# A change to a kernel

A Trainium2 kernel in raw Bass for eight cores. Each change is traced through the code before it is run; then its result is given, and at the end why.

## The inputs

From the reference program:

~~~python
D_MODEL = 1024
BATCH = 8
SEQ = 2048
DEPTH = 2
DEC_BATCH = 128
DEC_SEQ = 4
N_AB = (DEPTH + 1) // 2
N_C = DEPTH // 2
CHUNK = 64
EPS = 1e-6
D_FF = 2816
HGRN_HEADS = 4
HGRN_HEAD_DIM = 128
HGRN_WIDTH = HGRN_HEADS * HGRN_HEAD_DIM
SSM_HEADS = 8
SSM_HEAD_DIM = 64
SSM_INNER = SSM_HEADS * SSM_HEAD_DIM
SSM_GROUPS = 2
SSM_STATE = 128
CONV_W = 4
CONV_DIM = SSM_INNER + 2 * SSM_GROUPS * SSM_STATE
AB_PROJ = 4 * HGRN_WIDTH + SSM_INNER + CONV_DIM + SSM_HEADS
AB_SPLITS = (HGRN_WIDTH, 2 * HGRN_WIDTH, 3 * HGRN_WIDTH, 4 * HGRN_WIDTH,
             4 * HGRN_WIDTH + SSM_INNER, 4 * HGRN_WIDTH + SSM_INNER + CONV_DIM)
AB_WIDTH = HGRN_WIDTH + SSM_INNER
GLA_HEADS = 4
GLA_HEAD_K = 128
GLA_HEAD_V = 256
GLA_KEY = GLA_HEADS * GLA_HEAD_K
GLA_VAL = GLA_HEADS * GLA_HEAD_V
GK_RANK = 16
GK_NORMALIZER = 16.0
GLA_PROJ = 2 * GLA_KEY + 2 * GLA_VAL + GK_RANK
GLA_SPLITS = (GLA_KEY, 2 * GLA_KEY, 2 * GLA_KEY + GLA_VAL, 2 * GLA_KEY + 2 * GLA_VAL)
def setup_inputs(seed: int = 0) -> dict:
    key = jax.random.key(seed)
    keys = list(jax.random.split(key, 29))
    def normal(i, shape, scale):
        return jax.random.normal(keys[i], shape, jnp.float32) * scale
    def gain(i, shape):
        return 1.0 + normal(i, shape, 0.02)
    dt0 = jnp.exp(jax.random.uniform(keys[20], (N_AB, SSM_HEADS), jnp.float32,
                                     minval=math.log(1e-3), maxval=math.log(1e-1)))
    return {
        "x_prompt": normal(0, (BATCH, SEQ, D_MODEL), 1.0),
        "x_sample": normal(1, (DEC_BATCH, DEC_SEQ, D_MODEL), 1.0),
        "state_hgrn": normal(2, (N_AB, DEC_BATCH, HGRN_HEADS, HGRN_HEAD_DIM, HGRN_HEAD_DIM), 0.5),
        "state_ssm": normal(3, (N_AB, DEC_BATCH, SSM_HEADS, SSM_HEAD_DIM, SSM_STATE), 0.5),
        "state_conv": normal(4, (N_AB, DEC_BATCH, CONV_W - 1, CONV_DIM), 1.0),
        "state_gla": normal(5, (N_C, DEC_BATCH, GLA_HEADS, GLA_HEAD_K, GLA_HEAD_V), 1.0),
        "norm_ffn1": gain(6, (DEPTH, D_MODEL)),
        "norm_mix": gain(7, (DEPTH, D_MODEL)),
        "norm_ffn2": gain(8, (DEPTH, D_MODEL)),
        "norm_final": gain(9, (D_MODEL,)),
        "ffn1_w_in": normal(10, (DEPTH, D_MODEL, 2 * D_FF), D_MODEL ** -0.5),
        "ffn1_w_out": normal(11, (DEPTH, D_FF, D_MODEL), D_FF ** -0.5),
        "ffn2_w_in": normal(12, (DEPTH, D_MODEL, 2 * D_FF), D_MODEL ** -0.5),
        "ffn2_w_out": normal(13, (DEPTH, D_FF, D_MODEL), D_FF ** -0.5),
        "ab_w_in": normal(14, (N_AB, D_MODEL, AB_PROJ), D_MODEL ** -0.5),
        "ab_w_out": normal(15, (N_AB, AB_WIDTH, D_MODEL), AB_WIDTH ** -0.5),
        "hgrn_lb_logits": normal(16, (N_AB + 1, HGRN_WIDTH), 0.1),
        "hgrn_norm": gain(17, (N_AB, HGRN_HEAD_DIM)),
        "ssm_conv_w": normal(18, (N_AB, CONV_W, CONV_DIM), CONV_W ** -0.5),
        "ssm_conv_b": normal(19, (N_AB, CONV_DIM), 0.02),
        "ssm_dt_bias": dt0 + jnp.log(-jnp.expm1(-dt0)),
        "ssm_a_log": jnp.log(jax.random.uniform(keys[21], (N_AB, SSM_HEADS), jnp.float32, minval=1.0, maxval=16.0)),
        "ssm_d": gain(22, (N_AB, SSM_HEADS)),
        "ssm_norm": gain(23, (N_AB, SSM_INNER)),
        "gla_w_in": normal(24, (N_C, D_MODEL, GLA_PROJ), D_MODEL ** -0.5),
        "gla_w_gk": normal(25, (N_C, GK_RANK, GLA_KEY), GK_RANK ** -0.5),
        "gla_b_gk": normal(26, (N_C, GLA_KEY), 0.1),
        "gla_norm": gain(27, (N_C, GLA_HEAD_V)),
        "gla_w_out": normal(28, (N_C, GLA_VAL, D_MODEL), GLA_VAL ** -0.5),
    }
~~~

## The kernel

This version passes the check below. Parts that the changes do not touch are left out, as marked.

~~~python
import contextlib
import math
import numpy as np
import ml_dtypes
import concourse.bass as bass
import concourse.mybir as mybir
from concourse.bass_utils import run_bass_kernel_spmd
F32 = mybir.dt.float32
BF16 = mybir.dt.bfloat16
AF = mybir.ActivationFunctionType
ALU = mybir.AluOpType
N_CORES = 8
D = 1024
DFF = 2816
SEQ = 2048
NT = 17
TTOK = 2112
# ... lines 18 to 26 left out
    def n(self, it, name):
        return it * len(self.names) + self.names.index(name) + 1
    def at(self, it, name):
        self.count += 1
        assert self.count == self.n(it, name), (self.count, it, name)
        return self.s
# ... lines 33 to 53 left out
HS_A = "q g f1 f2 f3 lf v eg en ee kt " + " ".join("c%d" % i for i in range(16)) + " o sq l e"
GS_P = "g0 g1 q k z v kt sc " + " ".join("i%d" % i for i in range(16)) + " " + " ".join("u%d" % i for i in range(16)) + " sq0 sq1"
GS_D = "q z t lf gg qd ki gs ke sm " + " ".join(("w%d " % (i // 4) if i % 4 == 0 else "") + "s%d" % i for i in range(16)) + " rs on0 on1 oa0 oa1"
GS_A = "g0 g1 k z1 z2 v eg en ee kt " + " ".join("c%d" % i for i in range(16)) + " o sq0 sq1 l e"
# ... lines 58 to 61 left out
MTS_D = ("d1 d2 da ee xd xe cm g0 m0 w0 g1 m1 w1 et " + " ".join("z%d k%d x%d n%d0 n%d1 n%d2 n%d3" % ((i,) * 7) for i in range(16))
# ... lines 63 to 78 stand in the diff
        return nc.dram_tensor(name, list(shape), dt, kind="ExternalInput").ap()
    def dout(name, shape):
        return nc.dram_tensor(name, list(shape), F32, kind="ExternalOutput").ap()
    xp = din("xp", [SEQ, D])
    xs = din("xs", [64, D])
    norm_ffn1 = din("norm_ffn1", [2, D])
    norm_mix = din("norm_mix", [2, D])
    norm_ffn2 = din("norm_ffn2", [2, D])
    norm_final = din("norm_final", [D])
# ... lines 88 to 125 left out
    cvp = dout("cvp", [3, 1024])
# ... lines 127 to 133 stand in the diff
            return st.enter_context(nc.sbuf_tensor(name, list(shape), dt))
        def sem(name):
            return st.enter_context(nc.semaphore(name))
        def steps(name, names):
            return Steps(sem(name), names)
        X = sb("X", [128, NT, D])
        hT = sb("hT", [128, 8, TTOK], BF16)
        aT = sb("aT", [128, 11, TTOK], BF16)
        Wo = sb("Wo", [128, 11, D], BF16)
# ... lines 143 to 163 left out
        PS = [st.enter_context(nc.psum_tensor("ps%d" % i, [128, 512], F32)) for i in range(8)]
        PB = [p[:].bitcast(BF16) for p in PS]
        aTf = aT[:].rearrange("p a b -> p (a b)").bitcast(F32)
# ... lines 167 to 213 left out
        Xf = X[:].rearrange("p t d -> p (t d)")
        Xb = Xf.bitcast(BF16)
        aTb = aT[:].rearrange("p a b -> p (a b)")
# ... lines 217 to 220 left out
        SSB, RSB = [tiny[:, 12 + 2 * i:14 + 2 * i] for i in range(2)], [tiny[:, 16 + 2 * i:18 + 2 * i] for i in range(2)]
# ... lines 222 to 245 stand in the diff
        Vp = [Wob[:, 6144 + 512 * i:6656 + 512 * i].rearrange("p (t v) -> p t v", t=4) for i in range(2)]
# ... lines 247 to 249 left out
        XDp, XEp, ONp = Wob[:, 9728:10240], Wob[:, 10240:10752], Wob[:, 10752:11264]
        WS = [sg[c // 4][:, (c % 4) * 128:(c % 4) * 128 + 128] for c in range(7)]
# ... lines 252 to 258 stand in the diff
        ld_s0, ld_cs0 = sem("ld_s0"), sem("ld_cs0")
        ld_sn = [sem("ld_sn%d" % i) for i in range(2)]
        st_out, st_s0 = sem("st_out"), sem("st_s0")
        st_sn = [sem("st_sn%d" % i) for i in range(2)]
# ... lines 263 to 269 left out
        xu = steps("xu", "m")
# ... lines 271 to 273 left out
        hqP, hqA, hqD = steps("hqP", "q va vb"), steps("hqA", "q va ga vb gb"), steps("hqD", "q ga gb")
        hgD, hgA = steps("hgD", "sc qd ki de"), steps("hgA", "eg en")
        hcP, hcA = steps("hcP", "kt sc oi u0 u1 o"), steps("hcA", "kt b0 b1 b2 b3 b4 b5 b6 b7")
        hcD = steps("hcD", "sm w0 w1 w2 w3 w4 w5 w6 w7")
        hoA, hoG, hoD, hoP = steps("hoA", "sq"), steps("hoG", "ms pw gr"), steps("hoD", "rd on"), steps("hoP", "t")
# ... lines 279 to 281 left out
        dtP, dtA, dtD = steps("dtP", "p tr"), steps("dtA", "e ln tk ec"), steps("dtD", "a c0 c1 c2 c3")
        tbP, tbA = steps("tbP", "bt cb yi yx u"), steps("tbA", "bt ex msb")
        tbD, tbG = steps("tbD", "mn xd de cm m0 m1 y1 y2 p q"), steps("tbG", "sb xe y3")
# ... lines 285 to 353 left out
        XU = {"f0": 0, "m0": 68, "f1": 70, "f2": 138, "m1": 206, "f3": 240, "end": 308}
# ... lines 355 to 361 left out
        def bc8(a, r):
            return a[0:r].unsqueeze(2).to_broadcast([r, 8, 64])
        def h8(a):
            return a.rearrange("p (h q) -> p h q", q=64)
# ... lines 366 to 376 left out
        def _(e):
# ... lines 378 to 386 left out
            for dst, src in ((DTB, dt_bias), (AROW, a_log), (DROW, ssm_d)):
                e.dma_start(out=dst, in_=src[0].partition_broadcast(128)).then_inc(ld_sp, 16)
            e.dma_start(out=SNW, in_=ssm_norm[0].rearrange("(c p) -> p c", p=128)).then_inc(ld_sp, 16)
            e.dma_start(out=DTBc, in_=dt_bias[0].unsqueeze(1)).then_inc(ld_sp, 16)
            e.dma_start(out=ACOL, in_=a_log[0].unsqueeze(1)).then_inc(ld_sp, 16)
# ... lines 392 to 398 stand in the diff
                    e.dma_start(out=cscr[t // 4], in_=CUMF).then_inc(st_cu, 16)
                b = t - 3
# ... lines 401 to 417 stand in the diff
            for c in range(8):
# ... lines 419 to 424 left out
            e.dma_start(out=ssp.rearrange("(a b) p n -> (b p) a n", b=2), in_=Y.rearrange("p (a n) -> p a n", a=4)).then_inc(st_out, 16)
# ... lines 426 to 439 stand in the diff
            e.dma_start(out=CS0T, in_=cs0.rearrange("s j f -> (s j) f")).then_inc(ld_cs0, 16)
# ... lines 441 to 474 left out
        def _(e):
# ... lines 476 to 502 left out
            def pool_ho(i):
                e.wait_ge(hoD.s, hoD.n(i, "rd"))
                e.tensor_scalar(out=SSH, in0=SSH, scalar1=1.0 / 128, scalar2=EPS, op0=ALU.mult, op1=ALU.add).then_inc(hoG.at(i, "ms"), 1)
                e.wait_ge(hoG.s, hoG.n(i, "ms"))
# ... lines 507 to 513 stand in the diff
                e.wait_ge(tbG.s, tbG.n(b, "y3"))
                x = XTK[b // 4 % 2][:, b % 4, :]
                e.tensor_tensor(out=Y, in0=Y, in1=x, op=ALU.add).then_inc(teG.at(b, "y4"), 1)
                e.wait_ge(teG.s, teG.n(b, "y4"))
                e.wait_ge(zD.s, zD.n(b // 4 * 4 + 3, "s"))
                e.tensor_tensor(out=Y, in0=Y, in1=ZSp[:, b % 4, :], op=ALU.mult).then_inc(teG.at(b, "y5"), 1)
# ... lines 520 to 524 left out
            def pool_x(b):
                e.wait_ge(tbD.s, tbD.n(b, "xd"))
# ... lines 527 to 539 stand in the diff
                e.wait_ge(nxG.s, nxG.n(o, "ms"))
                e.tensor_tensor(out=NXR[o % 2], in0=NXS[o % 2], in1=NEGH[:, 0:1], op=ALU.pow).then_inc(nxG.at(o, "pw"), 1)
# ... lines 542 to 548 stand in the diff
            for t in range(AB_T):
# ... lines 550 to 571 stand in the diff
        def pe_tr(e, ns, tt, b):
# ... lines 573 to 741 left out
        def pe_ab(e):
# ... lines 743 to 747 left out
            def forget(i):
                if i % 4 == 0:
                    ev_wait(e, 1, i + 3)
                b = ring.take(e, ("f", i), hfA, i, "t")
                fm(("f", i), b, i // 4).then_inc(hfP.at(i, "f"), 1)
# ... lines 753 to 755 left out
            def value(i, half):
# ... lines 757 to 769 left out
            def x_tokens(n):
                q, c = n // 8, CVO[n % 8]
                e.wait_ge(cvD.s, cvD.n(n, "s"))
                b = ring.take(e, ("xt", n), xtA, q * 4 + c, "e")
                for ti in range(4):
                    m = e.transpose(out=PS[b][:, ti * 128:(ti + 1) * 128], in_=ACC[n % 2][:, ti * 128:(ti + 1) * 128], identity=identF)
                m.then_inc(xtP.at(q * 4 + c, "t"), 1)
# ... lines 777 to 823 left out
            def out_t(i):
                e.wait_ge(hoD.s, hoD.n(i, "on"))
                b = bk3.take(e, ("ho", i), hoE, i, "oa")
                for ti in range(4):
                    m = e.transpose(out=PB[b][:, ti * 128:(ti + 1) * 128], in_=ONp[:, ti * 128:(ti + 1) * 128], identity=ident[:, :])
                m.then_inc(hoP.at(i, "t"), 1)
# ... lines 830 to 841 left out
            def ssd(b):
# ... lines 843 to 881 left out
            def project(o):
# ... lines 883 to 892 left out
            def norm_t(o):
                e.wait_ge(nxD.s, nxD.n(o, "hn"))
                b = ring.take(e, ("nx", o), nxE, o, "c")
                for c in range(8):
                    m = e.transpose(out=PB[b][:, c * 128:(c + 1) * 128], in_=hn[o % 2][:, c * 128:(c + 1) * 128], identity=ident[:, :])
                m.then_inc(nxP.at(o, "t"), 1)
            e.wait_ge(xu.s, X_DONE[1])
            e.wait_ge(ld_wdt, 16)
            e.wait_ge(ld_sp, 16 * 23)
            forget(0)
            forget(1)
# ... lines 904 to 906 left out
            value(0, 0)
# ... lines 908 to 913 stand in the diff
                    channels(2 * t)
                if t + 1 < 16:
                    value(t + 1, 0)
                    value(t + 1, 1)
# ... lines 918 to 921 left out
# ... lines 922 to 933 stand in the diff
                if t < 16:
                    inter(t)
                if 4 <= t < 20:
# ... lines 937 to 954 stand in the diff
# ... lines 955 to 1222 left out
        def act_gla(e, P_, D_, A_, it, n, h):
# ... lines 1224 to 1237 left out
            else:
                for half in range(2):
                    e.wait_ge(P_.s, P_.n(it, "v%d" % half))
                    e.activation(out=VT[:, half * 2:half * 2 + 2, :], in_=PS[(5, 0)[half]][:, :].rearrange("p (t v) -> p t v", t=2),
                                 func=AF.Copy).then_inc(A_.at(it, "v%d" % half), 1)
# ... lines 1243 to 1248 stand in the diff
                h = i % 4
                e.activation(out=TF[i % 2], in_=TF[i % 2], func=AF.Ln, scale=O2[:, h:h + 1], bias=OB[:, h:h + 1]).then_inc(lnA.at(i, "l"), 1)
            def decays(i):
                e.wait_ge(hgD.s, hgD.n(i, "sc"))
                if i > 0:
                    e.wait_ge(hgD.s, hgD.n(i - 1, "de"))
                e.activation(out=EG, in_=TF[i % 2], func=AF.Exp, bias=LNH).then_inc(hgA.at(i, "eg"), 1)
                e.activation(out=EN, in_=TF[i % 2], func=AF.Exp, scale=-1.0).then_inc(hgA.at(i, "en"), 1)
            def query(i):
# ... lines 1258 to 1260 left out
                e.activation(out=QVp, in_=PS[ring.of[("q", i)]][:, :], func=AF.Tanh, scale=0.5).then_inc(hqA.at(i, "q"), 1)
            def value(i, half):
# ... lines 1263 to 1273 stand in the diff
                e.wait_ge(cvP.s, cvP.n(n, "x"))
# ... lines 1275 to 1279 left out
                e.activation(out=ACC[n % 2], in_=p, func=AF.Identity, scale=CWh[:, c, 3:4], bias=CBh[:, c:c + 1]).then_inc(cvA.at(n, "a0"), 1)
            def conv_tanh(n):
                e.wait_ge(cvD.s, cvD.n(n, "t3"))
                if n > 0:
                    e.wait_ge(cvD.s, cvD.n(n - 1, "s"))
                e.activation(out=TH, in_=ACC[n % 2], func=AF.Tanh).then_inc(cvT.at(n, "th"), 1)
            def x_tokens(n):
                q, c = n // 8, CVO[n % 8]
                e.wait_ge(xtP.s, xtP.n(q * 4 + c, "t"))
                if q >= 2:
                    e.wait_ge(teG.s, teG.n(q * 4 - 5, "y4"))
                e.activation(out=XTK[q % 2][:, :, c * 128:(c + 1) * 128], in_=PS[ring.of[("xt", n)]][:, :].rearrange("p (t f) -> p t f", t=4),
                             func=AF.Copy).then_inc(xtA.at(q * 4 + c, "e"), 1)
# ... lines 1293 to 1299 left out
            def keys(i):
                e.wait_ge(hcP.s, hcP.n(i, "kt"))
                if i > 0:
                    e.wait_ge(hcP.s, hcP.n(i - 1, "u1"))
                e.activation(out=KTp.rearrange("p t k -> p (t k)"), in_=PB[3][:, 0:512], func=AF.Copy).then_inc(hcA.at(i, "kt"), 1)
            def states(i):
# ... lines 1306 to 1308 left out
                for c in range(8):
                    e.wait_ge(hcD.s, hcD.n(i, "w%d" % c))
                    src, dst = (WS[c], SBFp[:, c, :]) if c < 7 else (WC[:, h, :], SBC[q % 2][:, h, :])
                    e.activation(out=dst, in_=src, func=AF.Copy, scale=DECS[:, i, c:c + 1]).then_inc(hcA.at(i, "b%d" % c), 1)
            def squares(i):
                e.wait_ge(hcP.s, hcP.n(i, "o"))
                if i > 0:
                    e.wait_ge(hoD.s, hoD.n(i - 1, "rd"))
                e.activation(out=SQ, in_=PS[6][:, :], func=AF.Square).then_inc(hoA.at(i, "sq"), 1)
            def out_t(i):
                q, h = divmod(i, 4)
                e.wait_ge(hoP.s, hoP.n(i, "t"))
# ... lines 1321 to 1334 stand in the diff
                e.activation(out=MSBp, in_=MSp, func=AF.Copy).then_inc(tbA.at(b, "msb"), 1)
            def y_squares(b):
                e.wait_ge(teG.s, teG.n(b, "y5"))
                for g in range(2):
                    e.activation(out=junk[:, g * 256:(g + 1) * 256], in_=Y[:, g * 256:(g + 1) * 256], func=AF.Square,
                                 accum_out=SSB[b % 2][:, g:g + 1]).then_inc(teA.at(b, "s%d" % g), 1)
            def y_norm(b):
# ... lines 1342 to 1344 left out
                for g in range(2):
                    e.activation(out=YNp[:, g * 256:(g + 1) * 256], in_=Y[:, g * 256:(g + 1) * 256], func=AF.Copy,
                                 scale=RSB[b % 2][:, g:g + 1]).then_inc(teA.at(b, "n%d" % g), 1)
# ... lines 1348 to 1354 left out
            def steps_in(q):
# ... lines 1356 to 1358 left out
                e.activation(out=DTF, in_=PS[ring.of[("dt", q)]][0:8, :], func=AF.Exp, bias=DTBc).then_inc(dtA.at(q, "e"), 1)
            def steps_ln(q):
                e.wait_ge(dtA.s, dtA.n(q, "e"))
                e.activation(out=DTF, in_=DTF, func=AF.Ln, bias=1.0).then_inc(dtA.at(q, "ln"), 1)
            def steps_t(q):
                e.wait_ge(dtP.s, dtP.n(q, "tr"))
                if q >= 2:
# ... lines 1366 to 1372 stand in the diff
                    e.wait_ge(nxD.s, nxD.n(o - 2, "hn"))
# ... lines 1374 to 1378 left out
            def norm_t(o):
                e.wait_ge(nxP.s, nxP.n(o, "t"))
                e.activation(out=hT[:, :, o * 128:(o + 1) * 128], in_=PB[ring.of[("nx", o)]].rearrange("p (c n) -> p c n", c=8), func=AF.Copy).then_inc(nxE.at(o, "c"), 1)
# ... lines 1382 to 1384 left out
            forget(0)
            forget(1)
# ... lines 1387 to 1390 left out
            value(0, 0)
# ... lines 1392 to 1455 stand in the diff
        def act_mamba_s(e):
# ... lines 1457 to 1745 left out
            e.tensor_tensor(out=h8(A2[0:r]), in0=h8(PS[7][0:r, :]), in1=bc8(ECUM, r), op=ALU.mult).then_inc(D_.at(it, "y1"), 1)
# ... lines 1747 to 1755 left out
        def dve_yn(e, P_, D_, A_, it, r, last="s1"):
# ... lines 1757 to 1774 left out
            e.tensor_tensor(out=h8(XEND[0:r]), in0=h8(XDT[0:r]), in1=bc8(EEND, r), op=ALU.mult).then_inc(D_.at(it, "xe"), 1)
# ... lines 1776 to 1779 left out
        def dve_ab(e):
            def forget(i):
                h = i % 4
                e.wait_ge(hfA.s, hfA.n(i, "t"))
                e.tensor_scalar(out=KVp[i % 2], in0=TF[i % 2], scalar1=NO2[:, h:h + 1], scalar2=O2[:, h:h + 1], op0=ALU.mult, op1=ALU.add).then_inc(hfD.at(i, "k"), 1)
            def scan(i):
                e.wait_ge(lnA.s, lnA.n(i, "l"))
                e.tensor_tensor_scan(out=TF[i % 2], data0=resetP[:, :], data1=TF[i % 2], initial=0.0, op0=ALU.mult, op1=ALU.add).then_inc(hgD.at(i, "sc"), 1)
            def decays(i):
# ... lines 1789 to 1793 left out
                e.wait_ge(hgA.s, hgA.n(i, "en"))
                e.tensor_tensor(out=KIp, in0=KVp[i % 2], in1=EN, op=ALU.mult).then_inc(hgD.at(i, "ki"), 1)
                e.tensor_scalar(out=DECS[:, i, :], in0=EG.rearrange("p (c j) -> p c j", j=64)[:, :, 63], scalar1=2.0, scalar2=None, op0=ALU.mult).then_inc(hgD.at(i, "de"), 1)
            def query(i):
                e.wait_ge(hqA.s, hqA.n(i, "q"))
                e.scalar_tensor_tensor(out=QVp, in0=QVp, scalar=1.0, op0=ALU.add, in1=PS[ring.of[("q", i)]][:, :], op1=ALU.mult).then_inc(hqD.at(i, "q"), 1)
# ... lines 1800 to 1806 stand in the diff
# ... lines 1807 to 1818 left out
            def conv_silu(n):
                q, c = n // 8, CVO[n % 8]
                e.wait_ge(cvT.s, cvT.n(n, "th"))
                if c >= 4 and q >= 2:
                    e.wait_ge(tbP.s, tbP.n(q * 4 - 5, "u"))
                dst = ACC[n % 2] if c < 4 else BTp[q % 2][:, c - 4, :] if c < 6 else CTp[q % 2][:, c - 6, :]
                e.scalar_tensor_tensor(out=dst, in0=TH, scalar=1.0, op0=ALU.add, in1=ACC[n % 2], op1=ALU.mult).then_inc(cvD.at(n, "s"), 1)
# ... lines 1826 to 1831 left out
            def mask(i):
                e.wait_ge(hcP.s, hcP.n(i, "sc"))
                e.tensor_tensor(out=STm[:].rearrange("p (t i) -> p t i", t=4), in0=PS[4][:, :].rearrange("p (t i) -> p t i", t=4),
                                in1=maskP[:, :].unsqueeze(1).to_broadcast([128, 4, 128]), op=ALU.mult).then_inc(hcD.at(i, "sm"), 1)
            def states(i):
# ... lines 1837 to 1850 left out
            def reduce(i):
                e.wait_ge(hoA.s, hoA.n(i, "sq"))
                if i > 0:
                    e.wait_ge(hoG.s, hoG.n(i - 1, "pw"))
                e.tensor_reduce(out=SSH, in_=SQ.rearrange("p (t v) -> p t v", t=4), op=ALU.add, axis=mybir.AxisListType.X).then_inc(hoD.at(i, "rd"), 1)
            def out(i):
# ... lines 1857 to 1867 stand in the diff
                    e.wait_ge(tbP.s, tbP.n(b - 1, "yi"))
                    e.wait_ge(tbG.s, tbG.n(b - 1, "xe"))
                e.tensor_tensor(out=h8(XDp), in0=h8(XTK[q % 2][:, ti, :]), in1=bc8(TOK[q % 2][:, 0, ti, :], 128), op=ALU.mult).then_inc(tbD.at(b, "xd"), 1)
            def ssd_pair(b):
# ... lines 1872 to 1884 stand in the diff
                e.wait_ge(tbP.s, tbP.n(b, "yx"))
# ... lines 1886 to 1892 stand in the diff
                if b > 0:
                    e.wait_ge(tbA.s, tbA.n(b - 1, "msb"))
                e.tensor_tensor(out=h8(MSp), in0=h8(MSp), in1=bc8(DEC[b % 2], 128), op=ALU.mult).then_inc(tbD.at(b, "p"), 1)
                e.wait_ge(tbP.s, tbP.n(b, "u"))
                e.wait_ge(tbD.s, tbD.n(b, "p"))
                e.tensor_tensor(out=MSp, in0=MSp, in1=PS[4][:, :], op=ALU.add).then_inc(tbD.at(b, "q"), 1)
            def steps_in(q):
                e.wait_ge(dtA.s, dtA.n(q, "ln"))
# ... lines 1901 to 1908 left out
            def project(o):
                e.wait_ge(ld_xr[o % 2], 16 * (o // 2 + 1))
                for dh in range(2):
                    x = XR[o % 2][:, dh * 512:(dh + 1) * 512]
                    e.wait_ge(opP.s, opP.n(o, "ab"[dh]))
                    e.tensor_tensor(out=x, in0=PS[ring.of[("op", o, dh)]][:, :], in1=x, op=ALU.add).then_inc(opD.at(o, "ab"[dh]), 1)
            def norm(o):
                e.wait_ge(nxG.s, nxG.n(o, "pw"))
                if o == 0:
                    e.wait_ge(ld_g, 16 * 3)
                if o >= 2:
                    e.wait_ge(nxP.s, nxP.n(o - 2, "t"))
                e.scalar_tensor_tensor(out=hn[o % 2][:, :], in0=XR[o % 2], scalar=NXR[o % 2], op0=ALU.mult, in1=gain[:, :], op1=ALU.mult).then_inc(nxD.at(o, "hn"), 1)
# ... lines 1922 to 1928 stand in the diff
            forget(0)
            forget(1)
            query(0)
            gate(0, 0)
            gate(0, 1)
            scan(0)
            for t in range(AB_T):
                if t < 16:
                    decays(t)
                if t + 1 < 16:
# ... lines 1939 to 1957 stand in the diff
                    conv(2 * t + 1)
                if t % 4 == 0 and 4 <= t <= 16:
                    for zc in range(4):
                        z_gate(t - 4 + zc)
# ... lines 1962 to 1979 stand in the diff
# ... lines 1980 to 2017 left out
        def dve_out(e, layer, si):
            for ti, tt in enumerate(tiles_of(si)):
                r = rows(tt)
                for dh in range(2):
# ... lines 2022 to 2027 stand in the diff
# ... lines 2028 to 2144 left out
~~~

## The check

Each version is built for the chip and then run in the instruction-level simulator with its race detector on. The run must end, and the outputs must be finite and agree with the reference within bounds. A version can fail by a data race, a semaphore race, a deadlock, NaN or inf, wrong values, a read of memory that it has not written, or a refusal by the build. The simulator fills memory that was never written with NaN and refuses most reads of bytes that still belong to an earlier tile.

## Change 1, to the kernel above

~~~diff
--- before.py
+++ after.py
@@ -63,16 +63,16 @@
          + " y1 y2 y3 y4 y5 rq n0 n1")
 MTS_A = "e1 ln cu to ec ee xt bt x0 x1 yi te dp " + " ".join("s%d" % i for i in range(16)) + " sqa sqb l e oa"
 CVO = [4, 5, 6, 7, 0, 1, 2, 3]
-AB_T = 22
+AB_T = 23
 def ab_keys(t):
     if t < 0:
         return [("f", 0), ("f", 1), ("q", 0), ("vg", 0, 0), ("vg", 0, 1)]
-    out = [("q", t + 1)] if t + 1 < 16 else []
+    out = [("f", t + 2)] if t + 2 < 16 else []
+    out += [("q", t + 1)] if t + 1 < 16 else []
     out += [("cv", 2 * t)] if t < 16 else []
     out += [("vg", t + 1, 0), ("vg", t + 1, 1)] if t + 1 < 16 else []
     out += [("cv", 2 * t + 1)] if t < 16 else []
-    out += [("z", t - 4 + c) for c in range(4)] if t % 4 == 0 and 4 <= t <= 16 else []
-    return out + ([("f", t + 2)] if t + 2 < 16 else [])
+    return out + ([("z", t - 4 + c) for c in range(4)] if t % 4 == 0 and 4 <= t <= 16 else [])
 def build_program():
     nc = bass.Bass("TRN2", target_bir_lowering=False)
     def din(name, shape, dt=F32):
@@ -127,7 +127,7 @@
     cvs = dout("cvs", [16, 3, 1024])
     yp = dout("yp", [SEQ, D])
     ys = dout("ys", [64, D])
-    xscr = nc.dram_tensor("xscr", [SEQ, D], F32, kind="Internal").ap()
+    xscr = nc.dram_tensor("xscr", [TTOK, D], F32, kind="Internal").ap()
     cscr = nc.dram_tensor("cscr", [4, 8, 512], F32, kind="Internal").ap()
     with contextlib.ExitStack() as st:
         def sb(name, shape, dt=F32):
@@ -222,24 +222,24 @@
         NXS, NXR = [tiny[:, 20 + i:21 + i] for i in range(2)], [tiny[:, 22 + i:23 + i] for i in range(2)]
         TF, KVp = [aTf[:, 512 * i:512 * i + 512] for i in range(2)], [aTf[:, 1024 + 512 * i:1536 + 512 * i] for i in range(2)]
         EG, EN, QVp = aTf[:, 2048:2560], aTf[:, 2560:3072], aTf[:, 3072:3584]
-        GTp = [aTf[:, 3584 + 512 * i:4096 + 512 * i].rearrange("p (t v) -> p t v", t=4) for i in range(2)]
+        GTp = [g.rearrange("p (t v) -> p t v", t=4) for g in (aTf[:, 3584:4096], aTf[:, 4096:4608], Xf[:, 15824:16336])]
         XBp = [aTf[:, 4608 + 516 * i:5124 + 516 * i] for i in range(2)]
         ACC, TH = [aTf[:, 5640 + 512 * i:6152 + 512 * i] for i in range(2)], aTf[:, 6664:7176]
         SQ, Y, CBp = aTf[:, 7176:7688], aTf[:, 7688:8200], aTf[:, 8200:8456]
         WC = aTf[:, 8456:8968].rearrange("p (h v) -> p h v", h=4)
         MSp = aTf[:, 8968:9480]
-        WM = [Xb[:, 27776 + 1024 * i:28800 + 1024 * i] for i in range(4)] + [aTb[:, 18960 + 1024 * i:19984 + 1024 * i] for i in range(4)]
+        WM = [Xb[:, 27552 + 1024 * i:28576 + 1024 * i] for i in range(4)] + [aTb[:, 18960 + 1024 * i:19984 + 1024 * i] for i in range(4)]
         XTK = [Xf[:, 2048 * i:2048 * i + 2048].rearrange("p (t f) -> p t f", t=4) for i in range(2)]
         ZSp = Xf[:, 4096:6144].rearrange("p (t f) -> p t f", t=4)
-        CUMB = Xf[:, 6144:7168].rearrange("p (h i) -> p h i", h=8)
+        CUMB = [Xf[:, c:c + 1024].rearrange("p (h i) -> p h i", h=8) for c in (6144, 16384)]
         XR = [Xf[:, 7168 + 1024 * i:8192 + 1024 * i] for i in range(2)]
         BTp = [Xb[:, 18432 + 2048 * i:19456 + 2048 * i].rearrange("p (g n) -> p g n", g=2) for i in range(2)]
         CTp = [Xb[:, 19456 + 2048 * i:20480 + 2048 * i].rearrange("p (g n) -> p g n", g=2) for i in range(2)]
         MM, BTK, YNp, MSBp = Xb[:, 22528:23552], Xb[:, 23552:23808], Xb[:, 23808:24320], Xb[:, 24320:24832]
-        TOK = [Xf[:, 12416 + 128 * i:12544 + 128 * i].rearrange("p (k t h) -> p k t h", k=4, t=4) for i in range(2)]
-        DEC = [Xf[:, 12688 + 8 * i:12696 + 8 * i] for i in range(2)]
-        DECS = Xf[:, 12736:12864].rearrange("p (i c) -> p i c", c=8)
-        DTF, CUMF = Xf[0:8, 12864:13376], Xf[0:8, 13376:13888]
+        TOK = [Xf[:, 12416 + 96 * i:12512 + 96 * i].rearrange("p (k t h) -> p k t h", k=3, t=4) for i in range(2)]
+        DEC = [Xf[:, 12608 + 8 * i:12616 + 8 * i] for i in range(2)]
+        DECS = Xf[:, 12624:12752].rearrange("p (i c) -> p i c", c=8)
+        DTF, CUMF = Xf[0:8, 12752:13264], Xf[0:8, 13264:13776]
         OATH = [Wob[:, 2048 * i:2048 * i + 2048].rearrange("p (h n) -> p h n", h=4) for i in range(2)]
         OATB = [Wob[:, 4096 + 512 * i:4608 + 512 * i].rearrange("p (c n) -> p c n", c=4) for i in range(2)]
         QDp, KIp = Wob[:, 5120:5632], Wob[:, 5632:6144]
@@ -252,7 +252,7 @@
         ld_act, ld_sp = sem("ld_act"), sem("ld_sp")
         ld_x = [sem("ld_x%d" % i) for i in range(5)]
         ld_wr = [sem("ld_wr%d" % i) for i in range(8)]
-        ld_g, ld_xb, ld_cu, ld_wm, ld_wdt = sem("ld_g"), sem("ld_xb"), sem("ld_cu"), sem("ld_wm"), sem("ld_wdt")
+        ld_g, ld_xb, ld_xt, ld_cu, ld_wm, ld_wdt = sem("ld_g"), sem("ld_xb"), sem("ld_xt"), sem("ld_cu"), sem("ld_wm"), sem("ld_wdt")
         ld_xr, st_xr = [sem("ld_xr%d" % i) for i in range(2)], [sem("st_xr%d" % i) for i in range(2)]
         st_xs, st_cu = sem("st_xs"), sem("st_cu")
         ld_wo, ld_wgk = sem("ld_wo"), sem("ld_wgk")
@@ -392,7 +392,9 @@
             for tt in range(16):
                 e.wait_ge(xu.s, XU["m0"] - 34 + 2 * tt + 2)
                 e.dma_start(out=xscr[tt * 128:(tt + 1) * 128, :], in_=X[:, tt, :]).then_inc(st_xs, 16)
-            e.wait_ge(st_xs, 16 * 16)
+            e.wait_ge(xu.s, XU["m0"])
+            e.dma_start(out=xscr[2048:2112, :], in_=X[0:64, 16, :]).then_inc(st_xs, 16)
+            e.wait_ge(st_xs, 16 * 17)
             for t in range(AB_T):
                 if t % 4 == 3 and t < 16:
                     e.wait_ge(dtD.s, dtD.n(t // 4, "c3"))
@@ -401,17 +403,17 @@
                 if 0 <= b < 16:
                     if b % 4 == 0:
                         e.wait_ge(st_cu, 16 * (b // 4 + 1))
-                    if b > 0:
-                        e.wait_ge(tbD.s, tbD.n(b - 1, "m1"))
-                        e.wait_ge(tbG.s, tbG.n(b - 1, "xe"))
-                    e.dma_start(out=CUMB, in_=cscr[b // 4][:, b % 4 * 128:b % 4 * 128 + 128].partition_broadcast(128)).then_inc(ld_cu, 16)
-                o = t - 4
+                    if b >= 2:
+                        e.wait_ge(tbD.s, tbD.n(b - 2, "m1"))
+                        e.wait_ge(tbG.s, tbG.n(b - 2, "xe"))
+                    e.dma_start(out=CUMB[b % 2], in_=cscr[b // 4][:, b % 4 * 128:b % 4 * 128 + 128].partition_broadcast(128)).then_inc(ld_cu, 16)
+                o = t - 5
                 if 0 <= o < 16:
                     if o >= 2:
                         e.wait_ge(nxD.s, nxD.n(o - 2, "hn"))
                         e.wait_ge(st_xr[o % 2], 16 * (o // 2))
                     e.dma_start(out=XR[o % 2], in_=xscr[o * 128:(o + 1) * 128, :]).then_inc(ld_xr[o % 2], 16)
-                o = t - 5
+                o = t - 6
                 if 0 <= o < 16:
                     e.wait_ge(opD.s, opD.n(o, "b"))
                     e.dma_start(out=xscr[o * 128:(o + 1) * 128, :], in_=XR[o % 2]).then_inc(st_xr[o % 2], 16)
@@ -426,14 +428,16 @@
             for k in range(2):
                 e.wait_ge(st_xr[k], 16 * 8)
             ab_end(e)
-            for tt in range(16):
-                e.dma_start(out=X[:, tt, :], in_=xscr[tt * 128:(tt + 1) * 128, :]).then_inc(ld_xb, 16)
             for h in range(4):
                 if h == 0:
                     e.wait_ge(st_out, 16 * 13)
                 else:
                     e.wait_ge(st_s0, 16 * h)
                 e.dma_start(out=S0F[:, :, 0:128], in_=hs0[:, h].rearrange("s k v -> k s v")).then_inc(ld_s0, 16)
+                if h == 0:
+                    e.dma_start(out=X[0:64, 16, :], in_=xscr[2048:2112, :]).then_inc(ld_xt, 16)
+                    for tt in range(16):
+                        e.dma_start(out=X[:, tt, :], in_=xscr[tt * 128:(tt + 1) * 128, :]).then_inc(ld_xb, 16)
                 e.wait_ge(hsD.s, hsD.n(h, "s15"))
                 e.dma_start(out=hgs[:, h].rearrange("s k v -> k s v"), in_=S0F[:, :, 0:128]).then_inc(st_s0, 16)
             e.wait_ge(hsD.s, hsD.n(3, "oa"))
@@ -507,7 +511,7 @@
                 e.tensor_tensor(out=RSH, in0=SSH, in1=NEGH, op=ALU.pow).then_inc(hoG.at(i, "pw"), 1)
                 e.wait_ge(hoG.s, hoG.n(i, "pw"))
                 e.wait_ge(hqD.s, hqD.n(i, "gb"))
-                g = GTp[i % 2]
+                g = GTp[i % 3]
                 e.tensor_tensor(out=g, in0=g, in1=RSH.unsqueeze(2).to_broadcast([128, 4, 128]), op=ALU.mult).then_inc(hoG.at(i, "gr"), 1)
             def pool_y(b):
                 e.wait_ge(tbD.s, tbD.n(b, "y2"))
@@ -527,13 +531,13 @@
                 e.wait_ge(tbA.s, tbA.n(b, "ex"))
                 if b > 0:
                     e.wait_ge(tbP.s, tbP.n(b - 1, "u"))
-                e.tensor_tensor(out=h8(XEp), in0=h8(XDp), in1=bc8(CUMB[:, :, 127], 128), op=ALU.mult).then_inc(tbG.at(b, "xe"), 1)
+                e.tensor_tensor(out=h8(XEp), in0=h8(XDp), in1=bc8(CUMB[b % 2][:, :, 127], 128), op=ALU.mult).then_inc(tbG.at(b, "xe"), 1)
                 x = XTK[b // 4 % 2][:, b % 4, :]
                 e.tensor_tensor(out=h8(x), in0=h8(x), in1=bc8(DROW, 128), op=ALU.mult).then_inc(tbG.at(b, "y3"), 1)
             def pool_sub(b):
                 e.wait_ge(ld_cu, 16 * (b + 1))
                 e.wait_ge(dtA.s, dtA.n(b // 4, "tk"))
-                e.tensor_tensor(out=CUMB, in0=CUMB, in1=TOK[b // 4 % 2][:, 1, b % 4, :].unsqueeze(2).to_broadcast([128, 8, 128]), op=ALU.subtract).then_inc(tbG.at(b, "sb"), 1)
+                e.tensor_tensor(out=CUMB[b % 2], in0=CUMB[b % 2], in1=TOK[b // 4 % 2][:, 1, b % 4, :].unsqueeze(2).to_broadcast([128, 8, 128]), op=ALU.subtract).then_inc(tbG.at(b, "sb"), 1)
             def pool_nx(o):
                 e.wait_ge(nxA.s, nxA.n(o, "sq"))
                 e.tensor_scalar(out=NXS[o % 2], in0=NXS[o % 2], scalar1=1.0 / D, scalar2=EPS, op0=ALU.mult, op1=ALU.add).then_inc(nxG.at(o, "ms"), 1)
@@ -542,7 +546,7 @@
             e.dma_start(out=WDT[:], in_=ab_w_dt.rearrange("p (c n) -> p c n", c=8)).then_inc(ld_wdt, 16)
             load(CH[("cv", 0)] - 1)
             e.wait_ge(ff_o.s, ff_o.n(34 * 2 - 1, "m"))
-            e.wait_ge(st_xs, 16 * 16)
+            e.wait_ge(st_xs, 16 * 17)
             e.wait_ge(su_d.s, su_d.n(0, "nh"))
             for fc in range(8):
                 e.dma_start(out=WM[fc], in_=ab_w_out[0][fc * 128:(fc + 1) * 128, :]).then_inc(ld_wm, 16)
@@ -550,22 +554,21 @@
                 nxt = [CH[k] for k in ab_keys(t + 1)]
                 if t == 0:
                     load(CH[ab_keys(0)[-1]] + 1)
+                if 7 <= t < 23:
+                    pool_nx(t - 7)
                 if 1 <= t < 17:
                     pool_ho(t - 1)
-                if 5 <= t < 21:
-                    pool_y(t - 5)
+                if 4 <= t < 20:
+                    pool_sub(t - 4)
                 if nxt:
                     load(nxt[0] + 2)
                 if 5 <= t < 21:
+                    pool_y(t - 5)
                     pool_yr(t - 5)
                 if 4 <= t < 20:
                     pool_x(t - 4)
-                if 3 <= t < 19:
-                    pool_sub(t - 3)
                 if nxt:
                     load(nxt[-1] + 1)
-                if 5 <= t < 21:
-                    pool_nx(t - 5)
             load(len(CHUNKS))
         def ev_wait(e, ns, tt):
             e.wait_ge(EV[ns][0].s, EV[ns][0].n(EV[ns][1] + tt, "c"))
@@ -908,6 +911,8 @@
             value(0, 1)
             ev_wait(e, 1, 16)
             for t in range(AB_T):
+                if t + 2 < 16:
+                    forget(t + 2)
                 if t + 1 < 16:
                     query(t + 1)
                 if t < 16:
@@ -922,12 +927,16 @@
                 if t < 16:
                     intra(t)
                     updates(t)
+                if 6 <= t < 22:
+                    project(t - 6)
                 if 1 <= t < 17:
                     out_t(t - 1)
                 if t < 16:
                     channels(2 * t + 1)
-                    if t % 4 >= 2:
-                        x_tokens(2 * t)
+                if 7 <= t < 23:
+                    norm_t(t - 7)
+                if t < 16 and t % 4 >= 2:
+                    x_tokens(2 * t)
                 if t % 4 == 0 and 4 <= t <= 16:
                     for zc in range(4):
                         z_gate(t - 4 + zc)
@@ -937,18 +946,12 @@
                     ssd(t - 4)
                 if 5 <= t < 21:
                     y_t(t - 5)
-                if t + 2 < 16:
-                    forget(t + 2)
-                if t < 16 and t % 4 >= 2:
-                    x_tokens(2 * t + 1)
                 if t < 16 and t % 4 == 0:
                     steps_in(t // 4)
                 if t < 16 and t % 4 == 3:
                     steps_t(t // 4)
-                if 5 <= t < 21:
-                    project(t - 5)
-                if 6 <= t < 22:
-                    norm_t(t - 6)
+                if t < 16 and t % 4 >= 2:
+                    x_tokens(2 * t + 1)
             e.wait_ge(tbD.s, tbD.n(15, "q"))
             e.wait_ge(hcD.s, hcD.n(15, "w7"))
             for a in range(4):
@@ -1243,6 +1246,8 @@
         def act_ab(e):
             def forget(i):
                 e.wait_ge(hfP.s, hfP.n(i, "f"))
+                if i >= 2:
+                    e.wait_ge(hgA.s, hgA.n(i - 2, "en"))
                 e.activation(out=TF[i % 2], in_=PS[ring.of[("f", i)]][:, :], func=AF.Tanh, scale=0.5).then_inc(hfA.at(i, "t"), 1)
             def log_f(i):
                 e.wait_ge(hfD.s, hfD.n(i, "k"))
@@ -1263,11 +1268,12 @@
                 e.wait_ge(hqP.s, hqP.n(i, ("va", "vb")[half]))
                 if i >= 2 and half == 0:
                     e.wait_ge(hcP.s, hcP.n(i - 2, "u1"))
-                    e.wait_ge(hoD.s, hoD.n(i - 2, "on"))
+                if i >= 3 and half == 0:
+                    e.wait_ge(hoD.s, hoD.n(i - 3, "on"))
                 p = PS[ring.of[("v", i, half)]][:, :].rearrange("p (t v) -> p t v", t=2)
                 t = slice(half * 2, half * 2 + 2)
                 e.activation(out=Vp[i % 2][:, t, :], in_=p[:, :, 0:128], func=AF.Copy).then_inc(hqA.at(i, ("va", "vb")[half]), 1)
-                e.activation(out=GTp[i % 2][:, t, :], in_=p[:, :, 128:256], func=AF.Tanh, scale=0.5).then_inc(hqA.at(i, ("ga", "gb")[half]), 1)
+                e.activation(out=GTp[i % 3][:, t, :], in_=p[:, :, 128:256], func=AF.Tanh, scale=0.5).then_inc(hqA.at(i, ("ga", "gb")[half]), 1)
             def channels(n):
                 c = CVO[n % 8]
                 p = PS[ring.of[("cv", n)]][:, :]
@@ -1321,14 +1327,14 @@
                 if q >= 2:
                     e.wait_ge(opP.s, opP.n(q * 4 - 5, "b"))
                 e.activation(out=OATH[q % 2][:, h, :], in_=PB[3][:, 0:512], func=AF.Copy, scale=HNW5).then_inc(hoE.at(i, "oa"), 1)
-            def ssd(b):
-                q, ti = divmod(b, 4)
+            def b_tokens(b):
                 e.wait_ge(tbP.s, tbP.n(b, "bt"))
                 if b > 0:
                     e.wait_ge(tbP.s, tbP.n(b - 1, "u"))
                 e.activation(out=BTK, in_=PB[ring.of[("bt", b)]][:, 0:256], func=AF.Copy).then_inc(tbA.at(b, "bt"), 1)
+            def pairs(b):
                 e.wait_ge(tbD.s, tbD.n(b, "mn"))
-                e.activation(out=CUMB, in_=CUMB, func=AF.Exp).then_inc(tbA.at(b, "ex"), 1)
+                e.activation(out=CUMB[b % 2], in_=CUMB[b % 2], func=AF.Exp).then_inc(tbA.at(b, "ex"), 1)
             def state_b(b):
                 e.wait_ge(tbD.s, tbD.n(b, "q"))
                 e.wait_ge(tbP.s, tbP.n(b, "yx"))
@@ -1366,7 +1372,7 @@
                     e.wait_ge(tbD.s, tbD.n(q * 4 - 5, "y2"))
                 p = PS[ring.of[("dr", q)]][:, 0:64].rearrange("p (k t h) -> p k t h", k=2, t=4)
                 e.activation(out=TOK[q % 2][:, 0:2], in_=p, func=AF.Copy).then_inc(dtA.at(q, "tk"), 1)
-                e.activation(out=TOK[q % 2][:, 3], in_=p[:, 1], func=AF.Exp).then_inc(dtA.at(q, "ec"), 1)
+                e.activation(out=TOK[q % 2][:, 2], in_=p[:, 1], func=AF.Exp).then_inc(dtA.at(q, "ec"), 1)
             def norm_sq(o):
                 e.wait_ge(opD.s, opD.n(o, "b"))
                 if o >= 2:
@@ -1392,64 +1398,65 @@
             value(0, 1)
             for i in range(2):
                 log_f(i)
-            e.wait_ge(st_xs, 16 * 16)
+            e.wait_ge(st_xs, 16 * 17)
             for t in range(AB_T):
                 if t < 16:
                     decays(t)
+                if t + 2 < 16:
+                    forget(t + 2)
                 if t + 1 < 16:
                     query(t + 1)
                 if t < 16:
                     channels(2 * t)
+                if t + 1 < 16:
+                    value(t + 1, 0)
+                    value(t + 1, 1)
+                if t < 16:
+                    keys(t)
+                if 4 <= t < 20:
+                    b_tokens(t - 4)
+                if t < 16:
+                    conv_tanh(2 * t)
+                if t % 2 == 1 and t < 15:
+                    log_f(t + 1)
+                    log_f(t + 2)
+                    if t % 4 == 1:
+                        steps_ln(t // 4)
                 if 5 <= t < 21:
                     y_squares(t - 5)
                 if t < 16:
-                    keys(t)
-                if t + 1 < 16:
-                    value(t + 1, 0)
-                if t < 16:
-                    conv_tanh(2 * t)
-                if 4 <= t < 20:
-                    ssd(t - 4)
-                if t + 1 < 16:
-                    value(t + 1, 1)
-                if t < 16:
                     states(t)
+                if 1 <= t < 17:
+                    out_t(t - 1)
                 if 5 <= t < 21:
                     y_norm(t - 5)
-                if 1 <= t < 17:
-                    out_t(t - 1)
                 if t < 16:
                     channels(2 * t + 1)
-                    if t % 4 >= 2:
-                        x_tokens(2 * t)
+                if 7 <= t < 23:
+                    norm_t(t - 7)
+                if 4 <= t < 20:
+                    pairs(t - 4)
+                if t < 16 and t % 4 >= 2:
+                    x_tokens(2 * t)
                 if t % 4 == 0 and 4 <= t <= 16:
                     for zc in range(4):
                         z_gate(t - 4 + zc)
                 if t < 16:
                     squares(t)
+                    conv_tanh(2 * t + 1)
                 if 4 <= t < 20:
                     state_b(t - 4)
                 if 5 <= t < 21:
                     y_t(t - 5)
-                if t + 2 < 16:
-                    forget(t + 2)
                 if t < 16:
-                    conv_tanh(2 * t + 1)
-                    if t % 4 >= 2:
-                        x_tokens(2 * t + 1)
                     if t % 4 == 0:
                         steps_in(t // 4)
                     if t % 4 == 3:
                         steps_t(t // 4)
-                if 5 <= t < 21:
-                    norm_sq(t - 5)
+                    if t % 4 >= 2:
+                        x_tokens(2 * t + 1)
                 if 6 <= t < 22:
-                    norm_t(t - 6)
-                if t % 2 == 1 and t < 15:
-                    log_f(t + 1)
-                    log_f(t + 2)
-                    if t % 4 == 1:
-                        steps_ln(t // 4)
+                    norm_sq(t - 6)
             e.wait_ge(fs_p.s, fs_p.n(0, "t"))
             e.wait_ge(teA.s, teA.n(15, "n1"))
             e.activation(out=Y, in_=PS[4][:, :], func=AF.Copy).then_inc(fs_a.at(0, "t"), 1)
@@ -1800,7 +1807,7 @@
             def gate(i, half):
                 e.wait_ge(hqA.s, hqA.n(i, ("ga", "gb")[half]))
                 p = PS[ring.of[("v", i, half)]][:, :].rearrange("p (t v) -> p t v", t=2)
-                g = GTp[i % 2][:, half * 2:half * 2 + 2, :]
+                g = GTp[i % 3][:, half * 2:half * 2 + 2, :]
                 e.scalar_tensor_tensor(out=g, in0=g, scalar=1.0, op0=ALU.add, in1=p[:, :, 128:256], op1=ALU.mult).then_inc(hqD.at(i, ("ga", "gb")[half]), 1)
             def conv(n):
                 c, x = CVO[n % 8], XBp[n % 2]
@@ -1857,11 +1864,11 @@
                 e.wait_ge(hoG.s, hoG.n(i, "gr"))
                 if i > 0:
                     e.wait_ge(hoP.s, hoP.n(i - 1, "t"))
-                e.tensor_tensor(out=ONp, in0=PS[6][:, :], in1=GTp[i % 2].rearrange("p t v -> p (t v)"), op=ALU.mult).then_inc(hoD.at(i, "on"), 1)
+                e.tensor_tensor(out=ONp, in0=PS[6][:, :], in1=GTp[i % 3].rearrange("p t v -> p (t v)"), op=ALU.mult).then_inc(hoD.at(i, "on"), 1)
             def ssd_in(b):
                 q, ti = divmod(b, 4)
                 e.wait_ge(tbG.s, tbG.n(b, "sb"))
-                e.tensor_scalar(out=CUMB, in0=CUMB, scalar1=0.0, scalar2=None, op0=ALU.min).then_inc(tbD.at(b, "mn"), 1)
+                e.tensor_scalar(out=CUMB[b % 2], in0=CUMB[b % 2], scalar1=0.0, scalar2=None, op0=ALU.min).then_inc(tbD.at(b, "mn"), 1)
                 e.wait_ge(dtA.s, dtA.n(q, "tk"))
                 e.wait_ge(xtA.s, xtA.n(q * 4 + 3, "e"))
                 if b > 0:
@@ -1872,13 +1879,13 @@
                 q, ti = divmod(b, 4)
                 e.wait_ge(tbA.s, tbA.n(b, "ex"))
                 e.wait_ge(dtA.s, dtA.n(q, "ec"))
-                e.tensor_tensor(out=DEC[b % 2], in0=CUMB[:, :, 127], in1=TOK[q % 2][:, 3, ti, :], op=ALU.mult).then_inc(tbD.at(b, "de"), 1)
+                e.tensor_tensor(out=DEC[b % 2], in0=CUMB[b % 2][:, :, 127], in1=TOK[q % 2][:, 2, ti, :], op=ALU.mult).then_inc(tbD.at(b, "de"), 1)
                 e.wait_ge(tbP.s, tbP.n(b, "cb"))
                 e.tensor_tensor(out=CBp.rearrange("p (g i) -> p g i", g=2), in0=PS[7][:, 0:256].rearrange("p (g i) -> p g i", g=2),
                                 in1=maskF[:, :].unsqueeze(1).to_broadcast([128, 2, 128]), op=ALU.mult).then_inc(tbD.at(b, "cm"), 1)
                 e.wait_ge(tbD.s, tbD.n(b, "cm"))
                 for g in range(2):
-                    e.tensor_tensor(out=MM[:, g * 512:(g + 1) * 512].rearrange("p (h i) -> p h i", h=4), in0=CUMB[:, 4 * g:4 * g + 4, :],
+                    e.tensor_tensor(out=MM[:, g * 512:(g + 1) * 512].rearrange("p (h i) -> p h i", h=4), in0=CUMB[b % 2][:, 4 * g:4 * g + 4, :],
                                            in1=CBp[:, g * 128:(g + 1) * 128].unsqueeze(1).to_broadcast([128, 4, 128]), op=ALU.mult).then_inc(tbD.at(b, "m%d" % g), 1)
             def ssd_out(b):
                 q, ti = divmod(b, 4)
@@ -1886,7 +1893,7 @@
                 e.wait_ge(dtA.s, dtA.n(q, "ec"))
                 if b > 0:
                     e.wait_ge(teA.s, teA.n(b - 1, "n1"))
-                e.tensor_tensor(out=h8(Y), in0=h8(PS[5][:, :]), in1=bc8(TOK[q % 2][:, 3, ti, :], 128), op=ALU.mult).then_inc(tbD.at(b, "y1"), 1)
+                e.tensor_tensor(out=h8(Y), in0=h8(PS[5][:, :]), in1=bc8(TOK[q % 2][:, 2, ti, :], 128), op=ALU.mult).then_inc(tbD.at(b, "y1"), 1)
                 e.wait_ge(tbD.s, tbD.n(b, "y1"))
                 e.tensor_tensor(out=Y, in0=Y, in1=PS[7][:, :], op=ALU.add).then_inc(tbD.at(b, "y2"), 1)
                 e.wait_ge(tbD.s, tbD.n(b, "de"))
@@ -1922,7 +1929,7 @@
             e.wait_ge(ff_o.s, ff_o.n(34 * 2 - 1, "m"))
             e.memset(WC, 0.0).then_inc(ini_d.at(0, "sst"), 1)
             e.memset(MSp, 0.0).then_inc(ini_d.at(0, "sbf"), 1)
-            e.wait_ge(st_xs, 16 * 16)
+            e.wait_ge(st_xs, 16 * 17)
             e.memset(MSBp, 0.0).then_inc(ini_d.at(0, "ms"), 1)
             e.memset(tiny[:, 32:33], 0.0).then_inc(ini_d.at(0, "msb"), 1)
             e.wait_ge(ini_d.s, ini_d.n(0, "msb"))
@@ -1939,19 +1946,27 @@
                     query(t + 1)
                 if t < 16:
                     conv(2 * t)
+                if t + 1 < 16:
+                    gate(t + 1, 0)
+                    gate(t + 1, 1)
+                if 7 <= t < 23:
+                    norm(t - 7)
+                if t < 16:
+                    mask(t)
+                if 1 <= t < 17:
+                    out(t - 1)
+                if t + 2 < 16:
+                    forget(t + 2)
+                if t < 16:
+                    states(t)
+                if 6 <= t < 22:
+                    project(t - 6)
+                if t < 16:
+                    conv_silu(2 * t)
                 if 4 <= t < 20:
                     ssd_in(t - 4)
-                if 1 <= t < 17:
-                    out(t - 1)
-                if t < 16:
-                    mask(t)
                 if t + 1 < 16:
-                    gate(t + 1, 0)
-                if t < 16:
-                    conv_silu(2 * t)
-                    states(t)
-                if t + 1 < 16:
-                    gate(t + 1, 1)
+                    scan(t + 1)
                 if 4 <= t < 20:
                     ssd_pair(t - 4)
                 if t < 16:
@@ -1962,18 +1977,10 @@
                 if 4 <= t < 20:
                     ssd_out(t - 4)
                 if t < 16:
+                    reduce(t)
                     conv_silu(2 * t + 1)
-                if t + 2 < 16:
-                    forget(t + 2)
-                if 5 <= t < 21:
-                    project(t - 5)
-                    norm(t - 5)
-                if t < 16:
-                    reduce(t)
                 if t % 4 == 2 and t < 16:
                     steps_in(t // 4)
-                if t + 1 < 16:
-                    scan(t + 1)
             for h in range(4):
                 e.wait_ge(hcA.s, hcA.n(12 + h, "b7"))
                 e.tensor_scalar(out=WC[:, h, :], in0=WC[:, h, :], scalar1=DECS[:, 12 + h, 7:8], scalar2=None, op0=ALU.mult).then_inc(hxD.at(h, "s"), 1)
@@ -2022,6 +2029,8 @@
                     x = X[0:r, tt, dh * 512:(dh + 1) * 512]
                     o = dh if layer == 0 else 2 + tt * 2 + dh
                     e.wait_ge(op_p.s, op_p.n(o, "m"))
+                    if layer == 0:
+                        e.wait_ge(ld_xt, 16)
                     e.tensor_tensor(out=x, in0=PS[(ti * 2 + dh) % 4][0:r, :], in1=x, op=ALU.add).then_inc(xu.at(X_DONE[1] + o if layer == 0 else X_DONE[4] + o - 2, "m"), 1)
         def dve_init(e, k):
             e.memset(SST[:, :, :], 0.0).then_inc(ini_d.at(k, "sst"), 1)
~~~

### Trace

1. Hunks in order.
 - `AB_T` 22→23; `ab_keys` puts ("f", t+2) first.
 - `xscr` grows to 2112 rows.
 - `GTp` gets a third buffer at Xf 15824:16336. `WM[0:4]` moves to Xb 27552. `CUMB` becomes two buffers, Xf 6144 and 16384. `TOK`, `DEC`, `DECS`, `DTF`, `CUMF` are repacked.
 - New semaphore `ld_xt`.
 - Sync: tile 16 is saved and `st_xs` counts 17; `CUMB[b % 2]` loads wait on block b-2; XR load and store move one trip later; X reloads move inside the `h == 0` trip.
 - Pool: `GTp[i % 3]`, `CUMB[b % 2]`, a new order, `pool_sub(t - 4)`, `pool_nx(t - 7)`.
 - PE, Act, DVE: reordered trips; `forget` gains a wait on "en"; `value` waits on `on(i - 3)`; `ssd` splits into `b_tokens` and `pairs`; TOK index 3 becomes 2; `dve_out` waits on `ld_xt`.

2. Do the repacked areas of X overlap? MSBp ends at Xb 24832, which is Xf 12416. TOK takes 12416 to 12608 (2 × 96), DEC ends at 12624, DECS at 12752, DTF at 13264, CUMF at 13776. WM starts at Xb 27552 = Xf 13776 and ends at 15824. GTp[2] ends at 16336. CUMB[1] is 16384 to 17408, exactly tile 16 (17 × 1024 = 17408). TOK has k = 3, and indices 0:2 and 2 are used. No overlap.

3. Is tile 16 saved before it is overwritten? Sync waits `xu` at `XU["m0"]` = 68. Tiles 0 to 15 use 36 to 66, so 68 covers tile 16. The store is the 17th on `st_xs`, and sync waits 16 * 17 before any CUMB load. Pool, Act and DVE use 17 too. GTp[2] is first written by `value(2)` at t = 1, after Act's wait. The norm reads of tile 16 precede `ev_wait(e, 1, 16)` on PE. `steps_in(0)` and `dtD` "c3" at t = 3 follow that, before CUMB[1] is loaded at t = 4. Closed.

4. Is tile 16 back before `dve_out` adds to it? The load into `X[0:64, 16, :]` increments `ld_xt`, and layer 0 waits 16. It is issued before the `hsD` "s15" wait of h = 0. Rows 64 to 127 are not restored, but `rows(tt)` for this tile is 64, matching the 64 stored rows. The last CUMB[1] readers (b = 15) precede the final `st_xr` waits through y, the projection and `opD`.

5. GTp. `value(i, 0)` waits `hcP` u1(i-2) for Vp and `on(i - 3)` for GTp[i % 3]. For i = 3 it reuses GTp[0] after on(0), at DVE trip 1. Pool, DVE and Act all use i % 3. The gate product is written back before "gr" through `hqD` "gb". Closed by the on(i-3) wait.

6. TF. `forget(t+2)` now runs after `decays(t)` on Act and rewrites TF[t % 2]. The added wait on `hgA` en(t) covers both exponentials. KVp[t % 2] is rewritten by DVE after its own `ki`. `scan(t+1)` needs l(t+1): t = 1 logs 2 and 3, t = 13 logs 14 and 15. `hgD` counts stay sc, qd, ki, de.

7. Does the weight order match, and can pool block? PE consumes f, q, cv, vg, vg, cv, z, as `ab_keys` lists. Assuming the eight `ld_wr` semaphores are eight slots, at t = 8 `load(nxt[0] + 2)` waits for the key seven back, vg(9, 0), which PE consumes early in trip 8, before needing `pool_y` or `pool_x`. The body of `load` is left out. No cycle shows.

8. XR and hT. XR load o is at sync trip o+5, after hn(o-2) at DVE trip o+5, and `project(o)` is at o+6. The OATH wait at trip 4q+1 for opP(4q-5) is met because PE `project` precedes `out_t`. `norm_t(4k)` overwrites quarter k of hT at trip 4k+7, after its last readers, the z gates at 4k+4. Closed.

9. CUMB data hazards. Load b overwrites CUMB[b % 2] after m1(b-2) and xe(b-2). The other reader, "de", precedes m1 on DVE. The bytes are ordered.

10. CUMB completion counts. The load ends `.then_inc(ld_cu, 16)`, one semaphore for both buffers, and pool waits `e.wait_ge(ld_cu, 16 * (b + 1))`. Can load b be in flight while pool still waits for load b-1? Before, load b waited xe(b-1), which follows `pool_sub(b-1)`, so only one load was outstanding. Now run sync: at t = 3, b = 0, load 0 follows the `st_cu` wait. The XR branches are idle (o = -2, -3). At t = 4, b = 1: no `st_cu` wait since 1 % 4 is not 0, no `b >= 2` wait, t % 4 is not 3. Load 1 is issued directly behind load 0.

11. `pool_sub(0)` runs at pool trip 4 and waits `ld_cu` ≥ 16. By the Trainium skill's DMA page, up to 16 engines finish independently and add 1 each, and two DMAs in flight on one semaphore can fill the count before the first has landed. So increments of load 1 can complete the 16 while load 0 is partial.

12. Does a later trip close it? At t = 8, b = 5: load 5 waits m1(3), xe(3). Trip 7's XR branches wait hn(0) and opD(1). None needs `pool_sub(4)`, which runs at pool trip 8. Load 4 was issued at trip 7 and nothing observes its completion before load 5. At the last, b = 15 waits m1(13) and xe(13), while `pool_sub(14)` need not have run. The overlap is permitted throughout.

13. Do comparable loads avoid this? XR has `ld_xr[o % 2]`, one semaphore per slot. `st_cu` is waited right after each store. `ld_xb`, `st_xs` and `ld_xt` are used as totals or single loads. Only `ld_cu` has intermediate waits with two loads outstanding.

14. Weighing: storage, order counts and data hazards hold in the printed lines. The fault is the shared `ld_cu`, structural from b = 0 and 1, whatever the timing. The forecast is a semaphore race at the wait in `pool_sub`, the stale read being its consequence.

Verdict before the run: it fails with a semaphore race (chance of passing: 6 in 100).

### Result

The version failed with a semaphore race.

~~~text
SemaphoreRace: Pool (I-666) waits for semaphore $118 ld_cu >= 16, which can be met by SP (I-124) (incremented it to 16) and also by SP (I-125) (incremented it to 32): on hardware the wait may pass after either.
~~~

## Trying a fix

Steps 10 to 12 found this. I-666 is `pool_sub(0)` waiting for 16 on ld_cu ($118); I-124 and I-125 are loads 0 and 1, reaching 16 and 32. A repair needs one semaphore per `CUMB` slot, keeping both loads in flight. The other printed load streams need no such change.

~~~diff
--- before.py
+++ after.py
@@ -253,5 +253,6 @@
         ld_x = [sem("ld_x%d" % i) for i in range(5)]
         ld_wr = [sem("ld_wr%d" % i) for i in range(8)]
-        ld_g, ld_xb, ld_xt, ld_cu, ld_wm, ld_wdt = sem("ld_g"), sem("ld_xb"), sem("ld_xt"), sem("ld_cu"), sem("ld_wm"), sem("ld_wdt")
+        ld_g, ld_xb, ld_xt, ld_wm, ld_wdt = sem("ld_g"), sem("ld_xb"), sem("ld_xt"), sem("ld_wm"), sem("ld_wdt")
+        ld_cu = [sem("ld_cu%d" % i) for i in range(2)]
         ld_xr, st_xr = [sem("ld_xr%d" % i) for i in range(2)], [sem("st_xr%d" % i) for i in range(2)]
         st_xs, st_cu = sem("st_xs"), sem("st_cu")
@@ -407,5 +408,5 @@
                         e.wait_ge(tbD.s, tbD.n(b - 2, "m1"))
                         e.wait_ge(tbG.s, tbG.n(b - 2, "xe"))
-                    e.dma_start(out=CUMB[b % 2], in_=cscr[b // 4][:, b % 4 * 128:b % 4 * 128 + 128].partition_broadcast(128)).then_inc(ld_cu, 16)
+                    e.dma_start(out=CUMB[b % 2], in_=cscr[b // 4][:, b % 4 * 128:b % 4 * 128 + 128].partition_broadcast(128)).then_inc(ld_cu[b % 2], 16)
                 o = t - 5
                 if 0 <= o < 16:
@@ -536,5 +537,5 @@
                 e.tensor_tensor(out=h8(x), in0=h8(x), in1=bc8(DROW, 128), op=ALU.mult).then_inc(tbG.at(b, "y3"), 1)
             def pool_sub(b):
-                e.wait_ge(ld_cu, 16 * (b + 1))
+                e.wait_ge(ld_cu[b % 2], 16 * (b // 2 + 1))
                 e.wait_ge(dtA.s, dtA.n(b // 4, "tk"))
                 e.tensor_tensor(out=CUMB[b % 2], in0=CUMB[b % 2], in1=TOK[b // 4 % 2][:, 1, b % 4, :].unsqueeze(2).to_broadcast([128, 8, 128]), op=ALU.subtract).then_inc(tbG.at(b, "sb"), 1)
~~~

Load b now follows `xe(b - 2)`, which Pool issues after `pool_sub(b - 2)` has waited on the same slot. Each semaphore therefore has one load outstanding; its eight loads reach 128, and the wait of block b is 16 * (b // 2 + 1). One semaphore is added. The remaining risk is a use of `ld_cu` in left-out lines, or a second fault in the many reordered trips that this early stop hid. Chance of passing: 82 in 100.

The patched version passed the check.

The run confirms that the slot semaphores clear the reported race and that the reordered trips and new X layout pass together; it was not run on a chip. The patch cures the fault, keeps two `CUMB` loads in flight and gives up one more semaphore. The forecast's worry over `ld_cu` in left-out lines did not come true. No single hunk of the change was tested alone, so none is proven by itself.

## Why change 1 failed

The rule is on the DMA page of the Trainium skill: up to 16 engines finish independently, so two DMAs in flight must not share a semaphore on which a wait counts one of them and not the other.

Before the change, load b waited for `tbG.n(b - 1, "xe")`, which Pool issues after `pool_sub(b - 1)` has waited for load b-1. That kept one load in flight. A chip would be exposed too: by that page, `pool_sub(0)` could read partly landed data (not run).

The trace in hindsight. Steps 10 and 11 decided it, and they hold. Step 12 recounts correctly: the waits directly before load 5 are m1(3) and xe(3), while `pool_sub(4)` runs at Pool trip 8.

Step 7 rests on the left-out body of `load`, step 3 on unprinted norm reads, and step 13 in part on semaphores whose waits are not printed. The patched version keeps the X layout, the third `GTp` buffer and the reordered trips unchanged, so those doubts are settled for the simulator's check.

To carry over. When a buffer filled by DMA is doubled and the wait before the next load is relaxed from block b-1 to b-2, check whether load b is still ordered after the wait for load b-1. If it is not, give each slot its own completion semaphore, and let its wait count only that slot's loads.
